# A change to a kernel

A Trainium2 kernel in raw Bass. Each change is traced through the code before it is run; then its result is given, and at the end why.

## The inputs

From the reference program:

~~~python
D_MODEL = 1024
BATCH = 1
SEQ = 256
DEPTH = 1
N_MEM = 256
HEAD_DIM = 64
FOX_HEADS = D_MODEL // HEAD_DIM
FOX_W = FOX_HEADS * HEAD_DIM
SB_HEADS = D_MODEL // HEAD_DIM
SB_W = SB_HEADS * HEAD_DIM
LRU_W = D_MODEL
LRU_BLOCKS = D_MODEL // HEAD_DIM
LRU_BW = LRU_W // LRU_BLOCKS
LRU_CONV = 4
LRU_C = 8.0
MEM_HEADS = 4
MEM_HD = D_MODEL // MEM_HEADS
MEM_W = MEM_HEADS * MEM_HD
N_BRANCH = 4
BRANCH_W = D_MODEL
D_FF = ((8 * D_MODEL // 3 + 255) // 256) * 256
FFN_CONV = 3
Q_BLOCK = 128
EPS = 1e-6
N_IN = 3 * FOX_W + FOX_HEADS + 2 * LRU_W + 3 * SB_W + MEM_W + N_BRANCH * D_MODEL
DEPTH_2 = 2
GRID_W = 64
CTX_LEN = 256
BRANCH_W_2 = 512
NA_HEADS = 8
NA_DH = BRANCH_W_2 // NA_HEADS
NA_WIN_R = 8
NA_WIN_C = 16
DA_HEADS = 4
DA_DH = 64
DA_VD = 2 * DA_DH
DA_QK = DA_HEADS * 2 * DA_DH
GM_GROUPS = 4
GM_CHUNK = 128
GM_GW = BRANCH_W_2 // GM_GROUPS
N_BRANCH_2 = 3
N_EXPERTS = 16
EC_CAPACITY = 2
EXPERT_FF = 1024
ROPE_THETA = 10000.0
ROPE_AXIS = DA_DH // 2
N_MOD = 6
def setup_inputs(seed=0):
    out = dict(first_inputs(seed))
    for name, value in second_inputs(seed + 1).items():
        if name != "x":
            out[name + "_2"] = value
    return out
def setup_inputs(seed=0):
    import zlib
    import numpy as np
    out = dict(_drawn_inputs(seed))
    spreads = {}
    factors = {'attn_norm_g': 5.416,
     'mem_norm_g': 8.0,
     'fox_q_norm_g': 8.0,
     'fox_k_norm_g': 8.0,
     'lru_conv_b': 4.619,
     'lru_b_a': 21.411,
     'lru_b_x': 8.0,
     'mem_q_norm_g': 8.0,
     'mem_k_norm_g': 8.0,
     'b_gate': 8.0,
     'ffn_norm_g': 4.198,
     'ffn_conv_b': 8.0,
     'g_norm1_2': 3.32,
     'g_norm2_2': 4.277,
     'na_rpb_2': 25.742,
     'da_lam_q1_2': 7.172,
     'da_lam_k1_2': 8.0,
     'da_lam_q2_2': 5.335,
     'da_lam_k2_2': 43.196,
     'da_subln_g_2': 25.078,
     'gm_ln_g_2': 5.86,
     'gm_ln_b_2': 8.0,
     'gm_b_s_2': 3.535}
    for name, (base, spread) in spreads.items():
        noise = np.random.default_rng([zlib.crc32(name.encode()), seed]).standard_normal(out[name].shape)
        drawn = base * np.exp(spread * noise) if base else spread * noise
        out[name] = jnp.asarray(drawn.astype(out[name].dtype))
    for name, factor in factors.items():
        out[name] = (out[name] * factor).astype(out[name].dtype)
    return out
~~~

## The kernel

This version passes the check below. Parts that the changes do not touch are left out, as marked.

~~~python
from contextlib import ExitStack, contextmanager
import numpy as np
import concourse.bass as bass
from concourse import mybir
F32 = mybir.dt.float32
F32R = mybir.dt.float32r
ACT = mybir.ActivationFunctionType
ALU = mybir.AluOpType
AX = mybir.AxisListType
P = 128
D = 1024
DC = D // P
T = 256
# ... lines 14 to 16 left out
FF = 2816
FC = FF // P
LAYERS = 2
BW = 512
BC = BW // P
NA_HEADS = BW // HD
EXPERTS = 16
CAP = 2 * T // EXPERTS
MODC = 6 * DC
GRID = 64
# ... lines 27 to 29 left out
R = 4
PIECE = 1024
WORDS = 2 * PIECE
AHEAD = 3
# ... lines 34 to 41 stand in the diff
                  ("sb_add", 2 * T), ("sb_neg", 2 * T), ("cos", T), ("sin", T), ("before", 2 * T),
                  ("slots", CAP), ("head_sum", DC * 16), ("row_sum", 4 * 16)):
    CONSTS[_name] = (_at, _at + _n)
# ... lines 45 to 55 left out
PAR2 = {}
# ... lines 57 to 59 left out
    PAR2[_name] = (_at, _at + _n)
    _at += _n
N_PAR2 = _at
N_PAR = max(N_PAR1, N_PAR2)
TILE = DC * 512
STREAM_WORDS = (6 + 4 + 6 + 6 + 16 + 2 + FC // 2) * TILE + FC * D \
# ... lines 66 to 71 stand in the diff
        self.p = 0
        self.s = 0
        self.g = 0
        self.i = None
        self.pieces_per = 0
# ... lines 77 to 79 left out
    def base(self, kind):
        return self.rounds.get(kind, 0)
    def add(self, kind, n):
        self.rounds[kind] = self.base(kind) + n
# ... lines 84 to 89 stand in the diff
        v = self.g // NB + k
        return v if self.i is None else v + self.i * self.banks_per
def one(i):
    return slice(i, i + 1) if isinstance(i, int) else bass.ds(i, 1)
def span(i, n):
    return slice(i * n, i * n + n) if isinstance(i, int) else bass.ds(i * n, n)
def build(nc, a, out):
    ctx = ExitStack()
    with ctx:
        sb = lambda name, shape: ctx.enter_context(nc.sbuf_tensor(name, shape, F32))
        sem = lambda name: ctx.enter_context(nc.semaphore(name))
        with ExitStack() as place:
            ring = place.enter_context(nc.sbuf_tensor("ring", [P, R, WORDS], F32))
# ... lines 103 to 106 left out
        A = ctx.enter_context(nc.sbuf_tensor("A", [P, 2, DC, 2 * T], F32R))
        AH, AL = A[:, 0], A[:, 1]
# ... lines 109 to 112 left out
        par = sb("par", [P, N_PAR])
        MOD = sb("MOD", [P, MODC, 2])
        gmod = sb("gmod", [P, DC, 2])
        small = sb("small", [P, 64])
        rowst = sb("rowst", [16, 2 * T])
        ps = ctx.enter_context(nc.psum_tensor("ps", [P, 8, 512], F32))
        def cst(name):
            lo, hi = CONSTS[name]
            return const[:, lo:hi]
        def p1(name, c=0, n=1):
            lo = PAR1[name][0] + c
            return par[:, lo:lo + n]
        def p2(name, c=0, n=1):
            lo = PAR2[name][0] + c
            return par[:, lo:lo + n]
        ident = cst("ident")
        ones = cst("ones")
        def wk(at, *shape):
            n = int(np.prod(shape))
            v = WK[:, at:at + n]
            if len(shape) == 1:
                return v
            names = "abcd"[:len(shape)]
            return v.rearrange(f"p ({' '.join(names)}) -> p {' '.join(names)}",
                               **{x: s for x, s in zip(names[1:], shape[1:])})
        def f32(x):
            return x.bitcast(F32)
        landed = [sem(f"landed{s}") for s in range(R)]
        hi_done = [sem(f"hi_done{j}") for j in range(4)]
        lo_done = [sem(f"lo_done{j}") for j in range(4)]
        piece_used = [sem(f"piece_used{j}") for j in range(4)]
        bank_full = [sem(f"bank_full{b}") for b in range(NB)]
        bank_free = [sem(f"bank_free{b}") for b in range(NB)]
# ... lines 146 to 152 left out
        pool_step = sem("pool_step")
# ... lines 154 to 168 left out
        sb_incl = sem("sb_incl")
        sb_logw = sem("sb_logw")
        sb_w = sem("sb_w")
        norm_sq = sem("norm_sq")
        norm_sd = sem("norm_sd")
        norm_r = sem("norm_r")
        x_hi = sem("x_hi")
# ... lines 176 to 188 stand in the diff
        lru_xc = sem("lru_xc")
        lru_ri = sem("lru_ri")
# ... lines 191 to 199 left out
        silu_c = sem("silu_c")
        split_c = sem("split_c")
# ... lines 202 to 206 left out
        aff_exp = sem("aff_exp")
        affinities = sem("affinities")
# ... lines 209 to 221 stand in the diff
            def __call__(self, ins):
                ins.then_inc(self.sem, 1)
                self.n += 1
                self.eng.wait_ge(self.sem, self.n if self.i is None else self.n + self.i * self.per)
        @contextmanager
        def loop(eng, cur, n, pieces=0, banks=0, steps=None, steps_per=0):
            assert pieces % (2 * R) == 0 and banks % NB == 0
            p0, g0, ahead = cur.p, cur.g, cur.s - cur.p
# ... lines 230 to 247 left out
        def split_hi(act, cur):
            j, slot, at = cur.s % 4, cur.s // 2 % R, cur.s % 2 * PIECE
            act.wait_ge(landed[slot], cur.piece_use(cur.s, 1, 16, 2 * R))
            if cur.s >= 4:
                act.wait_ge(piece_used[j], cur.piece_use(cur.s))
            nc.scalar.activation(piece_hi[:, j, :], ring[:, slot, at:at + PIECE], ACT.Copy).then_inc(hi_done[j], 1)
# ... lines 254 to 273 stand in the diff
            nc.tensor.matmul(out_, l[0], r[0], start=first, stop=False)
            nc.tensor.matmul(out_, l[0], r[1], start=False, stop=False)
            return nc.tensor.matmul(out_, l[1], r[0], start=False, stop=last)
        def bank_parts(pe, cur, parts, turn=False):
            b = cur.bank()
            if cur.g >= NB:
                pe.wait_ge(bank_free[b], cur.bank_use())
            for rows, at, n, pairs in parts:
                for k, (l, r) in enumerate(pairs):
                    if turn:
                        last = nc.tensor.transpose(ps[0:rows, b, at:at + n], l, r)
                    else:
                        last = nc.tensor.matmul(ps[0:rows, b, at:at + n], l, r,
                                                start=(k == 0), stop=(k == len(pairs) - 1))
            last.then_inc(bank_full[b], 1)
            cur.g += 1
        def read_bank(eng, cur, mine, op, piece=False):
            b = cur.bank()
            if mine:
                eng.wait_ge(bank_full[b], cur.bank_use(1))
                if piece:
                    eng.sem_inc(piece_used[cur.p % 4], 1)
                op(ps[:, b, :]).then_inc(bank_free[b], 1)
            cur.g += 1
            if piece:
                next_piece(eng, cur)
        def skip_fm(eng, cur, banks, kc=DC):
            for j in range(banks):
                read_bank(eng, cur, False, None, piece=(kc == DC or j % 2 == 1))
        def fm_banks(pe, cur, moving, n, banks, kc=DC, ready=None):
            for c in range(banks):
                b = cur.bank()
                if cur.g >= NB:
                    pe.wait_ge(bank_free[b], cur.bank_use())
                for k in range(kc):
                    block = c * kc + k
                    if block % 8 == 0:
                        hi, lo = piece_of(pe, cur)
# ... lines 312 to 314 left out
                    last = three(ps[:, b, 0:n], (hi[:, at], lo[:, at]), moving(k), k == 0, k == kc - 1)
# ... lines 316 to 338 left out
        def copies(eng, who, cur, dst, banks, n, scale=1.0, func=None, tm=False):
# ... lines 340 to 342 left out
                def op(bank, j=j):
                    if who == "act":
                        return nc.scalar.activation(dst(j), bank[:, 0:n], func or ACT.Copy, scale=scale)
                    return nc.vector.tensor_scalar(dst(j), bank[:, 0:n], scale, None, ALU.mult)
# ... lines 347 to 357 left out
        SQ = wk(0, DC, 2 * T)
# ... lines 359 to 361 left out
        def skip_banks(cur, n):
            cur.g += n
# ... lines 364 to 417 left out
            def product(r):
                pe.wait_ge(att_saved, CREDIT + base + r)
                for a, rows, col, pairs in at["pv"](r):
                    if a < len(chunks):
                        pe.wait_ge(att_copied, CREDIT + cbase + r * len(chunks) + a + 1)
                    for j, (l, m) in enumerate(pairs):
                        last = nc.tensor.matmul(ps[rows, 6 + col // 512, col % 512:col % 512 + T], l, m,
                                                start=(j == 0), stop=(j == len(pairs) - 1))
                last.then_inc(att_y, 1)
# ... lines 427 to 467 left out
            def save(r):
                act.wait_ge(att_y, CREDIT + base + r + 1)
                dst, src = at["save"](r)
                nc.scalar.activation(dst, src, ACT.Copy).then_inc(att_saved, 1)
# ... lines 472 to 534 left out
            def save(r):
                return y[:, r, y0:y0 + T], ps[:, 6, 0:T]
            return dict(n=n, nk=nk, diff=diff, bias=bias, qk=qk, pv=pv, save=save)
        YT = wk(6400 + 6144, 4, DC, T)
        QT, KT, VT = wk(6400, DC, T), wk(6400 + 2048, DC, T), wk(6400 + 4096, TT, D)
# ... lines 540 to 554 left out
                def op(bank, c=c):
                    dst = XT[:, c, col0:col0 + n]
                    if who == "act":
                        return nc.scalar.activation(dst, bank[:, 0:n], ACT.Copy)
                    return nc.vector.tensor_copy(dst, bank[:, 0:n])
                read_bank(eng, cur, (who == "act") == (c % 2 == 0), op)
        def main_norm_pe(pe, cur, n, split=True):
# ... lines 562 to 571 left out
        def main_norm_act(act, cur, steps, n, shift=None, split=True):
# ... lines 573 to 593 left out
        def main_norm_dve(dve, cur, steps, n, gain, shift=None, split=True):
# ... lines 595 to 631 left out
        def head_norm_pe(pe, cur, h, between=lambda: None):
# ... lines 633 to 647 left out
        def head_norm_act(act, cur, steps, h, after_squares=lambda: None, between=lambda: None):
# ... lines 649 to 657 left out
        def qk_written(eng, cur, behind=0):
            for g in (cur.g - behind - 2, cur.g - behind - 1):
                eng.wait_ge(bank_free[g % NB], g // NB + 1)
        def head_norm_dve(dve, cur, steps, h, between=lambda: None):
# ... lines 662 to 672 left out
                def op(bank, c=c):
                    for x, _, cols, gain, _ in h["parts"]:
                        ins = nc.vector.scalar_tensor_tensor(x[:, c, :], x[:, c, :], gain(c), bank[:, cols],
                                                             ALU.mult, ALU.mult)
                    return ins
# ... lines 678 to 685 left out
        def qk_pe(pe, cur, kq=0, kk=0, ready=None):
            fm_banks(pe, cur, in_a(kq)(T), T, DC, ready=ready)
            fm_banks(pe, cur, in_a(kk)(T), T, DC)
        def v_pe(pe, cur, kv=0):
            for _ in range(2):
                tm_tile(pe, cur, kv, TT)
        def qk_read(eng, who, cur, q_scale=1.0):
# ... lines 693 to 745 left out
        def sb_pe(pe, cur):
# ... lines 747 to 754 left out
            def sums(r):
                L = SB_L[r % 2]
# ... lines 757 to 836 left out
                def op(bank, c=c):
                    nc.scalar.activation(LR[:, c, :], bank[:, 0:T], ACT.Sigmoid, bias=p1("b_a", c))
                    return nc.scalar.activation(LI[:, c, :], bank[:, T:2 * T], ACT.Sigmoid, bias=p1("b_x", c))
# ... lines 840 to 883 left out
        def merge_loop(eng, cur, branches, kc, one_branch, steps=None, per=0):
# ... lines 885 to 911 left out
                        def op(bank, j=j):
                            b = {} if bias is None else {"bias": bias(i, 4 * h + j)}
                            return nc.scalar.activation(GATE[:, j, 0:n], bank[:, 0:n], ACT.Sigmoid, **b)
# ... lines 915 to 930 left out
                        def op(bank, j=j):
                            steps(nc.vector.tensor_tensor(GATE[:, j, 0:n], GATE[:, j, 0:n], bank[:, 0:n], ALU.mult))
                            m = MIXT[:, 4 * h + j, 0:n]
                            return nc.vector.tensor_tensor(m, m, GATE[:, j, 0:n], ALU.add)
# ... lines 935 to 948 left out
        def out_dve(dve, cur, n, gain=None):
# ... lines 950 to 953 left out
                    def op(bank, c=c):
                        if gain is None:
                            return nc.vector.tensor_tensor(XT[:, c, 0:n], XT[:, c, 0:n], bank[:, 0:n], ALU.add)
                        for st in range(n // T):
                            tok = slice(st * T, (st + 1) * T)
                            ins = nc.vector.scalar_tensor_tensor(XT[:, c, tok], bank[:, tok], gain(c, st),
                                                                 XT[:, c, tok], ALU.mult, ALU.add)
                        return ins
# ... lines 962 to 969 left out
        def up_loop(eng, cur, tile_, steps=None, per=0):
# ... lines 971 to 984 left out
        def up_dve(dve, cur, steps):
# ... lines 986 to 988 left out
            def tile_(n):
                for j in range(2):
                    f = FH[:, one(2 * n + j), :].squeeze(1)
                    def op(bank, j=j):
                        return nc.vector.tensor_copy(FG_RAW[:, j, :], bank[:, 0:T])
                    read_bank(dve, cur, True, op, piece=True)
                for j in range(2):
# ... lines 996 to 1003 left out
                    nc.vector.scalar_tensor_tensor(f[:, 2:T], FG_RAW[:, j, 0:T - 2], par1("ffn_w", 2 * n + j),
                                                   f[:, 2:T], ALU.mult, ALU.add).then_inc(conv_done, 1)
                    g = cur.g + j
                    dve.wait_ge(bank_full[g % NB], cur.bank_use(1 + g // NB - cur.g // NB))
                    dve.sem_inc(piece_used[cur.p % 4], 1)
# ... lines 1009 to 1011 left out
                    def op(bank, f=f):
                        return nc.vector.tensor_tensor(f, f, bank[:, 0:T], ALU.mult)
# ... lines 1014 to 1035 left out
            down_read(act, cur, None)
        def down_dve(dve, cur):
            split_x_dve(dve, cur, [(FH[:, s, :], FHR[:, 0, s, :], FHR[:, 1, s, :]) for s in FGROUPS])
# ... lines 1039 to 1117 stand in the diff
            steps(nc.vector.tensor_scalar(gmod[:, :, :], MOD[:, which * DC:(which + 1) * DC, :], 1.0, None, ALU.add))
            steps(nc.vector.tensor_tensor(gmod[:, :, :], gmod[:, :, :], gb, ALU.mult))
        def proj2_pe(pe, cur, nq, ready=None, between=lambda: None):
# ... lines 1121 to 1124 left out
        def proj2_read(eng, who, cur, nq, between=lambda: None):
# ... lines 1126 to 1145 left out
                    def op(bank, c=c):
                        return nc.vector.tensor_tensor(ROT[:, c, :], bank[:, 0:T], cst("sin"), ALU.mult)
# ... lines 1148 to 1196 left out
        def gmlp_mix_pe(pe, cur, tt, layer):
# ... lines 1198 to 1201 left out
            for m in range(tt):
                g = cur.g - tt
                pe.wait_ge(bank_free[g % NB], g // NB + 1)
                bank_parts(pe, cur, [(P, c * P, P, [(GU[:, m, c * P:(c + 1) * P], ident)]) for c in range(BC)], turn=True)
        def gmlp_mix_dve(dve, cur, steps, tt):
            for m in range(tt):
                def op(bank, m=m):
                    for g in range(4):
                        u = GU[:, m, g * P:(g + 1) * P]
                        ins = nc.vector.scalar_tensor_tensor(u, bank[:, g * P:(g + 1) * P], p2("b_s", g), u,
                                                             ALU.add, ALU.mult)
                    return ins
                read_bank(dve, cur, True, op)
            skip_banks(cur, tt)
        def gmlp_mix_act(act, cur, tt):
            skip_banks(cur, tt)
# ... lines 1218 to 1224 stand in the diff
        PH = wk(18432, 4, EXPERTS * CAP)
# ... lines 1226 to 1235 stand in the diff
            tt = 2 * st
            wr = p2("w_router", 0, DC * 16).rearrange("p (k e) -> p k e", k=DC)
            bank_parts(pe, cur, [(P, m * 16, 16, [(HF[:, k, m * P:(m + 1) * P], wr[:, k, :]) for k in range(DC)])
# ... lines 1239 to 1243 left out
            pe.wait_ge(affinities, cur.base("route") + 1)
            bank_parts(pe, cur, [(16, m * P, P, [(AFF[:, m, :], ident)]) for m in range(tt)], turn=True)
            g = cur.g - 1
            pe.wait_ge(bank_free[g % NB], g // NB + 1)
            for e in range(EXPERTS):
                bank_parts(pe, cur, [(P, 0, st * T, [(sel[:, e, :], AFFT[:, 0:st * T])])])
            pe.wait_ge(onehot, 2 * cur.base("route") + 1)
# ... lines 1251 to 1256 left out
            pe.wait_ge(onehot, 2 * cur.base("route") + 2)
# ... lines 1258 to 1262 left out
        def route_act(act, cur, steps, st):
            tt = 2 * st
            act.wait_ge(aff_logits, cur.base("route") + 1)
# ... lines 1266 to 1272 left out
            for m in range(tt):
                if m == 0:
                    act.wait_ge(bank_free[(cur.g - 1) % NB], (cur.g - 1) // NB + 1)
                nc.scalar.activation(H2_HI[:, m, :], H2[:, m, :], ACT.Copy).then_inc(h2_hi, 1)
# ... lines 1277 to 1283 stand in the diff
                        GT[:, s, 2 * half:2 * half + 2, :], bank.rearrange("p (g t) -> p g t", g=2), ACT.Copy))
            cur.add("route", 1)
        def route_pool(pool, cur, st):
            for m in range(2 * st):
# ... lines 1288 to 1293 stand in the diff
            aux = AUX[:, 0:tt]
            wide = lambda x: x.unsqueeze(2).to_broadcast([P, tt, 16])
            g = cur.g
            dve.wait_ge(bank_full[g % NB], g // NB + 1)
# ... lines 1298 to 1301 left out
            dve.wait_ge(aff_exp, cur.base("route") + 1)
            steps(nc.vector.tensor_reduce(aux, aff, AX.X, ALU.add))
            steps(nc.vector.reciprocal(aux, aux))
            nc.vector.tensor_tensor(aff, aff, wide(aux), ALU.mult).then_inc(affinities, 1)
            dve.wait_ge(affinities, cur.base("route") + 1)
            skip_banks(cur, 2 * tt + 1)
            before = cst("before").rearrange("p (m t) -> p m t", m=2)
            for e in range(EXPERTS):
                if e >= 2:
                    dve.wait_ge(bank_free[(cur.g - 2) % NB], (cur.g - 2) // NB + 1)
                def op(bank, e=e):
                    for s in range(st):
                        for m in range(2):
                            row, av = bank[:, s * T:(s + 1) * T], AFF[:, 2 * s + m, e:e + 1]
# ... lines 1316 to 1324 left out
            dve.wait_ge(bank_free[(cur.g - 1) % NB], (cur.g - 1) // NB + 1)
# ... lines 1326 to 1328 left out
            ph = PH.rearrange("p m (e s) -> p m e s", e=EXPERTS)
            for m in range(tt):
                ins = nc.vector.tensor_tensor(one_hot[:, m], slots, RANKS[:, 0, m, :].unsqueeze(2).to_broadcast([P, EXPERTS, CAP]),
                                              ALU.is_equal)
# ... lines 1333 to 1339 stand in the diff
            for m in range(tt):
                ins = nc.vector.tensor_tensor(ph[:, m], f32(one_hot[:, m]), AFF[:, m, :].unsqueeze(2).to_broadcast([P, EXPERTS, CAP]),
                                              ALU.mult)
# ... lines 1343 to 1481 stand in the diff
                                     for s in range(st)])
        def scatter_dve(dve, cur, st):
            for c in range(DC):
                def op(bank, c=c):
                    for s in range(st):
                        tok = slice(s * T, (s + 1) * T)
                        ins = nc.vector.scalar_tensor_tensor(XT[:, c, tok], bank[:, tok], MOD[:, 5 * DC + c, s:s + 1],
                                                             XT[:, c, tok], ALU.mult, ALU.add)
                    return ins
# ... lines 1491 to 1509 left out
        def _(sp):
            def load(t, j):
                sp.dma_start(ring[:, j, :], a["stream"][one(t)].rearrange("a p w -> (a p) w")).then_inc(landed[j], 16)
# ... lines 1513 to 1518 left out
            with sp.Fori(0, N_SLOTS // R - 1) as i:
                for j in range(R):
                    q = 2 * j + 1
                    sp.wait_ge(piece_used[q % 4], i * 2 + (q // 4 + 1))
# ... lines 1523 to 1796 left out
        def _(pool):
# ... lines 1798 to 1822 left out
            pool.dma_start(par[:, 0:N_PAR2], a["par2"][0]).then_inc(loads, 16)
# ... lines 1824 to 1826 left out
            for layer in range(LAYERS):
# ... lines 1828 to 1846 left out
                barrier(pool, cur)
                barrier(pool, cur)
# ... lines 1849 to 1855 stand in the diff
                if layer < LAYERS - 1:
                    pool.dma_start(par[:, 0:N_PAR2], a["par2"][layer + 1]).then_inc(loads, 16)
# ... lines 1858 to 1864 left out
def _rows(w):
    return w.reshape(-1, P, w.shape[1]).transpose(1, 0, 2)
def _stream(x):
    parts = []
    def put(w):
        parts.append(w.reshape(P, -1))
    def tm(w, lo, hi):
        w = _rows(w)
        for c in range(lo, hi, 512):
            put(w[:, :, c:c + 512])
# ... lines 1875 to 1892 left out
    fm(x["w_out"][0], 0, D)
    for j in range(FC // 2):
        fm(x["w_up"][0], j * 256, (j + 1) * 256)
# ... lines 1896 to 1902 stand in the diff
        for n in range(3):
            for h in range(2):
                lo = 8 * BW + n * D + h * 512
                fm(w, lo, lo + 512)
# ... lines 1907 to 1917 stand in the diff
    for w in parts:
        while w.shape[1]:
# ... lines 1920 to 1923 left out
def _constants():
# ... lines 1925 to 1930 left out
    row = (i[:, None] + P * np.arange(2)[None, :])
# ... lines 1932 to 1938 left out
    place = np.where((f < 32)[:, None], (t // GRID)[None, :], (t % GRID)[None, :]).astype(np.float32)
# ... lines 1940 to 1956 left out
    for name, (lo, hi) in CONSTS.items():
# ... lines 1958 to 1961 left out
def _params(table, values, n):
    par = np.zeros((P, n), np.float32)
    for name, (lo, hi) in table.items():
# ... lines 1965 to 2022 left out
~~~

## The check

Each version is built for the chip and then run in the instruction-level simulator with its race detector on. The run must end, and the outputs must be finite and agree with the reference within bounds. A version can fail by a data race, a semaphore race, a deadlock, NaN or inf, wrong values, a read of memory that it has not written, or a refusal by the build. The simulator fills memory that was never written with NaN and refuses most reads of bytes that still belong to an earlier tile. The race detector takes semaphore waits and drains, with what follows from them, as order. Queue order serves between TensorE's matmuls and transposes, except in the row-tile case below; on another engine it does not order a compute instruction's write after an earlier compute instruction's read, whatever the distance. It also counts as data races, when nothing orders them, two engines on one PSUM bank and 32-partition quadrant, reads included; two matmuls from different row tiles of one tiling mode into one bank and quadrant; and two Pool instructions in which different Q7 cores both read or both write the same 16 partitions, the cores being counted from each operand's start partition. A wait on an engine's compute instruction covers its earlier compute instructions. Most reads of SBUF or PSUM bytes last written under another tensor's name are refused, padding included.

## Change 1, to the kernel above

~~~diff
--- before.py
+++ after.py
@@ -34,8 +34,6 @@
 NB = 8
 CREDIT = 4
 WK_WORDS = 20736
-XS_CHUNK = 3 * 64
-XS_WORDS = DC * XS_CHUNK
 CONSTS = {}
 _at = 0
 for _name, _n in (("ident", P), ("tri", P), ("ones", P), ("swap", P), ("causal", 2 * T),
@@ -66,6 +64,17 @@
     + LAYERS * ((12 + 8) * TILE + 3 * 2 * (TILE + BC * 512) + (2 + 6 * EXPERTS) * TILE)
 N_SLOTS = STREAM_WORDS // WORDS + 2
 assert STREAM_WORDS % WORDS == 0
+ADA_PIECES = 12 * TILE // PIECE
+EXPERT_PIECES = 6 * TILE // PIECE
+PIECES = STREAM_WORDS // PIECE
+LAYER_PIECES = (PIECES - ((6 + 4 + 6 + 6 + 16 + 2 + FC // 2) * TILE + FC * D) // PIECE) // LAYERS
+RAW = np.zeros(PIECES + 64, bool)
+for _l in range(LAYERS):
+    _lo = PIECES - (LAYERS - _l) * LAYER_PIECES
+    RAW[_lo:_lo + ADA_PIECES] = True
+    RAW[_lo + LAYER_PIECES - EXPERTS * EXPERT_PIECES:_lo + LAYER_PIECES] = True
+RAW_BEFORE = np.concatenate([[0], np.cumsum(RAW)])
+assert ADA_PIECES % 8 == 0 and EXPERT_PIECES % 8 == 0
 class Cursor:
     def __init__(self, who):
         self.who = who
@@ -84,6 +93,9 @@
     def piece_use(self, piece, k=0, unit=1, period=4):
         v = unit * (piece // period + k)
         return v if self.i is None else v + self.i * (unit * (self.pieces_per // period))
+    def split_use(self, piece, k=0):
+        v = (piece - int(RAW_BEFORE[piece])) // 4 + k
+        return v if self.i is None else v + self.i * (self.pieces_per // 4)
     def bank(self):
         return self.g % NB
     def bank_use(self, k=0):
@@ -176,13 +188,12 @@
         x_lo = sem("x_lo")
         y_hi = sem("y_hi")
         y_lo = sem("y_lo")
-        moe_staged = sem("moe_staged")
         moe_h = sem("moe_h")
+        moe_g = sem("moe_g")
         moe_silu = sem("moe_silu")
         moe_hid = sem("moe_hid")
         moe_turned = sem("moe_turned")
         moe_copied = sem("moe_copied")
-        moe_split = sem("moe_split")
         moe_y = sem("moe_y")
         moe_saved = [sem(f"moe_saved{h}") for h in range(2)]
         lam_prod = sem("lam_prod")
@@ -209,13 +220,13 @@
         h2_hi = sem("h2_hi")
         h2_lo = sem("h2_lo")
         onehot = sem("onehot")
+        no_context = sem("no_context")
         conv_done = sem("conv_done")
         silu_done = sem("silu_done")
         gate_used = sem("gate_used")
         looped = [att_scores, att_nmax, att_read, att_exp, att_probs, att_turned, att_copied,
                   att_y, att_saved, sb_y, sb_saved, sb_z, sb_abs, sb_ln, sb_l,
-                  sb_incl, sb_logw, sb_w, moe_staged, moe_h, moe_silu, moe_hid, moe_turned, moe_copied,
-                  moe_split, moe_y, *moe_saved]
+                  sb_incl, sb_logw, sb_w]
         class Steps:
             def __init__(self, eng, sem):
                 self.eng, self.sem, self.n, self.i, self.per = eng, sem, 0, None, 0
@@ -254,20 +265,40 @@
             cur.s += 1
         def split_lo(dve, cur):
             j, slot, at = cur.s % 4, cur.s // 2 % R, cur.s % 2 * PIECE
-            dve.wait_ge(hi_done[j], cur.piece_use(cur.s, 1))
+            dve.wait_ge(hi_done[j], cur.split_use(cur.s, 1))
             nc.vector.tensor_tensor(ring_lo[:, slot, at:at + PIECE], ring[:, slot, at:at + PIECE],
                                     f32(piece_hi[:, j, :]), ALU.subtract).then_inc(lo_done[j], 1)
             cur.s += 1
         def next_piece(eng, cur, n=1):
             for _ in range(n):
                 cur.p += 1
+                if RAW[cur.s]:
+                    cur.s += 1
+                    continue
                 if cur.who == "act":
                     split_hi(eng, cur)
                 if cur.who == "dve":
                     split_lo(eng, cur)
+        def raw_piece(pe, cur):
+            slot, at = cur.p // 2 % R, cur.p % 2 * PIECE
+            assert RAW[cur.p]
+            pe.wait_ge(landed[slot], 16 * (cur.p // (2 * R) + 1))
+            cur.p += 1
+            return ring[:, slot, at:at + PIECE]
+        def raw_used(ins, cur):
+            ins.then_inc(piece_used[(cur.p - 1) % 4], 1)
+        def past_raw(eng, cur, n):
+            cur.p += n
+            while cur.s < cur.p + AHEAD:
+                if RAW[cur.s]:
+                    cur.s += 1
+                elif cur.who == "act":
+                    split_hi(eng, cur)
+                else:
+                    split_lo(eng, cur)
         def piece_of(pe, cur):
             j, slot, at = cur.p % 4, cur.p // 2 % R, cur.p % 2 * PIECE
-            pe.wait_ge(lo_done[j], cur.piece_use(cur.p, 1))
+            pe.wait_ge(lo_done[j], cur.split_use(cur.p, 1))
             cur.p += 1
             return piece_hi[:, j, :], ring_lo[:, slot, at:at + PIECE]
         def three(out_, l, r, first, last):
@@ -1039,79 +1070,70 @@
             def read(c):
                 return lambda bank: nc.vector.tensor_tensor(XT[:, c, 0:T], XT[:, c, 0:T], bank[:, 0:T], ALU.add)
             down_read(dve, cur, read)
-        cs = small[:, 40:56].rearrange("p (k s) -> p k s", k=DC)
-        AF = A.rearrange("p a k t -> p (a k t)")
-        ROWS = wk(0, 4, 512)
-        def split_place(at):
-            v = AF[:, at:at + XS_WORDS].rearrange("p (k c) -> p k c", k=DC)
-            return v[:, :, 0:64], v[:, :, 64:128]
-        def stationary(at, k):
-            at = at + k * XS_CHUNK
-            return AF[:, at:at + P], AF[:, at + 64:at + 64 + P]
-        CS_HI, CS_LO = split_place(0)
-        def rows_tile(pe, cur, xs, bank):
-            for j in range(4):
-                hi, lo = piece_of(pe, cur)
-                for q in range(2):
-                    k, w = 2 * j + q, slice(q * 512, q * 512 + 512)
-                    last = three(ps[:, bank, :], xs(k), (hi[:, w], lo[:, w]), k == 0, k == DC - 1)
-                if j < 3:
-                    last.then_inc(piece_used[(cur.p - 1) % 4], 1)
-            return last
+        ROWS = wk(0, 3, 512)
+        CS = wk(2048, DC, 32)
         def ada_pe(pe, cur):
             pe.wait_ge(split_c, cur.base("ada") + 1)
-            with loop(pe, cur, 3, pieces=16, banks=8):
-                rows_in = {}
-                def product(j):
-                    b = cur.bank()
-                    if cur.g >= NB:
-                        pe.wait_ge(bank_free[b], cur.bank_use())
-                    rows_tile(pe, cur, lambda k: stationary(0, k), b).then_inc(bank_full[b], 1)
-                    rows_in[j] = b, cur.bank_use(1)
-                    cur.g += 1
-                def turn(j):
-                    b, use = rows_in[j]
-                    pe.wait_ge(bank_free[b], use)
-                    bank_parts(pe, cur, [(P, 2 * c, 2, [(ROWS[0:2, j, c * P:(c + 1) * P], ident[0:2, 0:2])])
-                                         for c in range(4)])
-                product(0)
-                for j in range(1, 4):
-                    product(j)
-                    turn(j - 1)
-                turn(3)
+            filled = []
+            def product(g):
+                b = cur.bank()
+                if cur.g >= NB:
+                    pe.wait_ge(bank_free[b], cur.bank_use())
+                for k in range(DC):
+                    if k == 1 and g > 0:
+                        pe.wait_ge(bank_free[filled[g - 1][0]], filled[g - 1][1])
+                    for q in range(4):
+                        if q % 2 == 0:
+                            piece = raw_piece(pe, cur)
+                        last = nc.tensor.matmul(ps[32 * q:32 * q + 32, b, :], CS[:, k, :],
+                                                piece[:, q % 2 * 512:q % 2 * 512 + 512], start=(k == 0), stop=(k == DC - 1))
+                        if q % 2 == 1 and (k, q) != (DC - 1, 3):
+                            raw_used(last, cur)
+                last.then_inc(bank_full[b], 1)
+                filled.append((b, cur.bank_use(1)))
+                cur.g += 1
+            def turn(g):
+                b, use = filled[g]
+                pe.wait_ge(bank_free[b], use)
+                bank_parts(pe, cur, [(P, c * P, P, [(ROWS[:, g, c * P:(c + 1) * P], ident)]) for c in range(4)], turn=True)
+            product(0)
+            product(1)
+            turn(0)
+            product(2)
+            turn(1)
+            turn(2)
             cur.add("ada", 1)
         def ada_act(act, cur, layer):
             act.wait_ge(loads, 16 * LOADS["par"][layer])
-            nc.scalar.activation(cs, p2("c", 0, 2 * DC).rearrange("p (k s) -> p k s", k=DC), ACT.Silu)\
-                .then_inc(silu_c, 1)
-            act.wait_ge(silu_c, 2 * cur.base("ada") + 1)
-            nc.scalar.activation(CS_HI[:, :, 0:2], cs, ACT.Copy).then_inc(silu_c, 1)
-            with loop(act, cur, 3, pieces=16, banks=8):
-                for _ in range(16):
-                    next_piece(act, cur)
-                skip_banks(cur, 8)
+            act.wait_ge(silu_c, cur.base("ada") + 1)
+            nc.scalar.activation(CS[:, :, 0:2], p2("c", 0, 2 * DC).rearrange("p (k s) -> p k s", k=DC), ACT.Silu)\
+                .then_inc(split_c, 1)
+            skip_banks(cur, 6)
+            past_raw(act, cur, ADA_PIECES)
             cur.add("ada", 1)
         def ada_dve(dve, cur, steps, layer):
+            nc.vector.memset(CS[:, :, :], 0.0).then_inc(silu_c, 1)
             dve.wait_ge(loads, 16 * LOADS["par"][layer])
-            dve.wait_ge(silu_c, 2 * cur.base("ada") + 2)
-            nc.vector.tensor_tensor(CS_LO[:, :, 0:2], cs, f32(CS_HI[:, :, 0:2]), ALU.subtract).then_inc(split_c, 1)
-            with loop(dve, cur, 3, pieces=16, banks=8) as i:
-                def rows(j):
-                    next_piece(dve, cur, 3)
-                    read_bank(dve, cur, True, lambda bank: nc.vector.tensor_copy(ROWS[0:2, j, :], bank[0:2, :]),
-                              piece=True)
-                def add_bias(j):
-                    def op(bank):
-                        lo = i * 16 + 4 * j
-                        b = par[:, bass.ds(lo + PAR2["b_ada"][0], 4)].unsqueeze(2).to_broadcast([P, 4, 2])
-                        return nc.vector.tensor_tensor(MOD[:, bass.ds(lo, 4), :],
-                                                       bank[:, 0:8].rearrange("p (c s) -> p c s", c=4), b, ALU.add)
-                    read_bank(dve, cur, True, op)
-                rows(0)
-                for j in range(1, 4):
-                    rows(j)
-                    add_bias(j - 1)
-                add_bias(3)
+            pieces = ADA_PIECES // 3
+            def rows(g):
+                cur.p += pieces
+                dve.wait_ge(bank_full[cur.bank()], cur.bank_use(1))
+                dve.sem_inc(piece_used[(cur.p - 1) % 4], 1)
+                read_bank(dve, cur, True, lambda bank: nc.vector.tensor_copy(ROWS[:, g, :], bank))
+            def add_bias(g):
+                def op(bank):
+                    lo = PAR2["b_ada"][0] + 16 * g
+                    b = par[:, lo:lo + 16].rearrange("p (q c) -> p c q", q=4).unsqueeze(3).to_broadcast([P, 4, 4, 2])
+                    mod = MOD[:, 16 * g:16 * g + 16, :].rearrange("p (q c) s -> p c q s", q=4)
+                    return nc.vector.tensor_tensor(mod, bank.rearrange("p (c q r) -> p c q r", c=4, q=4)[:, :, :, 0:2], b, ALU.add)
+                read_bank(dve, cur, True, op)
+            rows(0)
+            rows(1)
+            add_bias(0)
+            rows(2)
+            add_bias(1)
+            add_bias(2)
+            past_raw(dve, cur, 0)
             cur.add("ada", 1)
         def gmod_dve(dve, steps, g, which):
             gb = p2(g, 0, DC).unsqueeze(2).to_broadcast([P, DC, 2])
@@ -1218,7 +1240,7 @@
             for m in range(tt):
                 read_bank(act, cur, True, lambda bank, m=m: nc.scalar.activation(
                     Y2[:, 2, :, m * P:(m + 1) * P], bank.rearrange("p (c t) -> p c t", c=BC), ACT.Copy))
-        XIN = wk(0, DC, 2, EXPERTS * CAP)
+        XIN = wk(0, DC, EXPERTS, 2, CAP)
         YE = wk(8192, 2, 4, D)
         H2 = wk(8192, 4, D)
         GT = wk(16384, 2, 4, T)
@@ -1226,10 +1248,8 @@
         AFF = small[:, 0:64].rearrange("p (m e) -> p m e", m=4)
         H2_HI, H2_LO = (A[:, j].rearrange("p k t -> p (k t)").rearrange("p (m d) -> p m d", m=4) for j in range(2))
         ONE = WKR[:, 18432:18432 + 4 * EXPERTS * CAP].rearrange("p (m e) -> p m e", m=4)
-        XS_AT = [0, XS_WORDS]
-        HIDT_AT = 2 * XS_WORDS
-        HIDT_HI, HIDT_LO = split_place(HIDT_AT)
-        SG, HID = wk(18432, 2, 512), wk(18432 + 1024, 2, 512)
+        HID, SG = wk(18432, 2, 512), wk(18432 + 1024, 512)
+        HIDT = wk(18432 + 1536, 4, P)
         CMP, RANKS, AUX = wk(16384, 2, 8, T), wk(4096, 2, 4, EXPERTS), wk(4224, 8)
         AFFT = rowst
         def route_pe(pe, cur, st):
@@ -1277,7 +1297,8 @@
             skip_banks(cur, EXPERTS)
             for s in range(st):
                 for c in range(DC):
-                    read_bank(act, cur, c % 2 == 0, lambda bank, s=s, c=c: nc.scalar.activation(XIN[:, c, s, :], bank, ACT.Copy))
+                    read_bank(act, cur, c % 2 == 0, lambda bank, s=s, c=c: nc.scalar.activation(
+                        XIN[:, c, :, s, :], bank.rearrange("p (e i) -> p e i", e=EXPERTS), ACT.Copy))
             for s in range(st):
                 for half in range(2):
                     read_bank(act, cur, True, lambda bank, s=s, half=half: nc.scalar.activation(
@@ -1288,6 +1309,10 @@
                 pool.wait_ge(h2_hi, cur.base("h2") + m + 1)
                 nc.gpsimd.tensor_tensor(H2_LO[:, m, :], H2[:, m, :], f32(H2_HI[:, m, :]), ALU.subtract).then_inc(h2_lo, 1)
             cur.add("h2", 2 * st)
+            if st == 1:
+                pool.wait_ge(onehot, 2 * cur.base("route") + 1)
+                nc.gpsimd.memset(XIN[:, :, :, 1, :], 0.0).then_inc(no_context, 1)
+            cur.add("route", 1)
         def route_dve(dve, cur, steps, st):
             tt = 2 * st
             aff = AFF[:, 0:tt, :]
@@ -1333,7 +1358,8 @@
             ins.then_inc(onehot, 1)
             for s in range(st):
                 for c in range(DC):
-                    read_bank(dve, cur, c % 2 == 1, lambda bank, s=s, c=c: nc.vector.tensor_copy(XIN[:, c, s, :], bank))
+                    read_bank(dve, cur, c % 2 == 1, lambda bank, s=s, c=c: nc.vector.tensor_copy(
+                        XIN[:, c, :, s, :], bank.rearrange("p (e i) -> p e i", e=EXPERTS)))
             for b in range(NB):
                 last = cur.g - 1 - (cur.g - 1 - b) % NB
                 dve.wait_ge(bank_full[b], last // NB + 1)
@@ -1343,139 +1369,97 @@
             ins.then_inc(onehot, 1)
             skip_banks(cur, 2 * st)
             cur.add("route", 1)
-        HB = [0, 2]
-        def experts(eng, cur, one_expert, steps=None, per=0):
-            with loop(eng, cur, EXPERTS // 4, pieces=96, steps=steps, steps_per=per) as i:
-                for j in range(4):
-                    one_expert(i, j, cur.base("moe") + j + i * 4)
+        ROWS_E = 2 * CAP
+        def halves_pe(pe, cur, lhs, bank, k):
+            piece = raw_piece(pe, cur)
+            for n in range(2):
+                last = nc.tensor.matmul(ps[64 * n:64 * n + 64, bank, :], lhs, piece[:, n * 512:n * 512 + 512],
+                                        start=(k == 0), stop=(k == DC - 1))
+            if k < DC - 1:
+                raw_used(last, cur)
+            return last
+        def experts_pe(pe, cur, st):
+            e0 = cur.base("moe")
+            if st == 1:
+                pe.wait_ge(no_context, 1)
+            for e in range(EXPERTS):
+                n = e0 + e
+                h1, h3 = 2 * (e % 2), 2 * (e % 2) + 1
+                if n >= 2:
+                    pe.wait_ge(moe_hid, n - 1)
+                for k in range(DC):
+                    if k == 3 and e > 0:
+                        pe.wait_ge(moe_saved[0], n)
+                    last = halves_pe(pe, cur, XIN[:, k, e].rearrange("p s i -> p (s i)"), h1, k)
+                last.then_inc(moe_h, 1)
+                for k in range(DC):
+                    if k == 3:
+                        pe.wait_ge(moe_silu, n + 1)
+                    last = halves_pe(pe, cur, XIN[:, k, e].rearrange("p s i -> p (s i)"), h3, k)
+                last.then_inc(moe_g, 1)
+                pe.wait_ge(moe_hid, n + 1)
+                if n >= 2:
+                    pe.wait_ge(moe_copied, n - 1)
+                for c in range(4):
+                    last = nc.tensor.transpose(ps[:, 4 + e % 2, c * P:(c + 1) * P], HID[:, e % 2, c * P:(c + 1) * P], ident)
+                last.then_inc(moe_turned, 1)
+                pe.wait_ge(moe_copied, n + 1)
+                if n >= 2:
+                    pe.wait_ge(moe_saved[0], n - 1)
+                    pe.wait_ge(moe_saved[1], n - 1)
+                for k in range(DC):
+                    at = k // 4 * 64
+                    last = halves_pe(pe, cur, HIDT[:, k % 4, at:at + 64], 6 + e % 2, k)
+                last.then_inc(moe_y, 1)
             cur.add("moe", EXPERTS)
-        def experts_pe(pe, cur, st):
-            rows = CAP * st
-            def turn(e, h):
-                pe.wait_ge(moe_hid, CREDIT + 2 * e + h + 1)
-                pe.wait_ge(moe_split, CREDIT + 2 * e + h - 1)
-                for c in range(4):
-                    last = nc.tensor.matmul(ps[:, 4 + h, c * rows:(c + 1) * rows],
-                                            HID[0:rows, h, c * P:(c + 1) * P], ident[0:rows, 0:rows],
-                                            start=True, stop=True)
-                last.then_inc(moe_turned, 1)
-            def down(n, j):
-                hi, lo = piece_of(pe, cur)
-                for q in range(2):
-                    k, w = 2 * j + q, slice(q * 512, q * 512 + 512)
-                    last = three(ps[:, 6 + n, :], stationary(HIDT_AT, k), (hi[:, w], lo[:, w]), k == 0, k == DC - 1)
-                if j < 3:
-                    last.then_inc(piece_used[(cur.p - 1) % 4], 1)
-                else:
-                    last.then_inc(moe_y, 1)
-            def one_expert(i, j, e):
-                xs = lambda k: stationary(XS_AT[j % 2], k)
-                pe.wait_ge(moe_staged, CREDIT + e + 1)
-                for h in range(2):
-                    pe.wait_ge(moe_hid, CREDIT + 2 * e + h - 1)
-                    rows_tile(pe, cur, xs, HB[h]).then_inc(piece_used[(cur.p - 1) % 4], 1)
-                    if h == 1:
-                        turn(e, 0)
-                    rows_tile(pe, cur, xs, HB[h] + 1).then_inc(moe_h, 1)
-                pe.wait_ge(moe_split, CREDIT + 2 * e + 1)
-                pe.wait_ge(moe_saved[0], CREDIT + e)
-                down(0, 0)
-                down(0, 1)
-                turn(e, 1)
-                pe.wait_ge(moe_saved[1], CREDIT + e)
-                down(1, 0)
-                down(1, 1)
-                pe.wait_ge(moe_split, CREDIT + 2 * e + 2)
-                down(0, 2)
-                down(0, 3)
-                down(1, 2)
-                down(1, 3)
-            experts(pe, cur, one_expert)
+        def save_expert(e, s, half, copy):
+            row = CAP * (e % 4)
+            return copy(YE[row:row + CAP, s, e // 4, half * 512:half * 512 + 512],
+                        ps[64 * half + CAP * s:64 * half + CAP * (s + 1), 6 + e % 2, :])
         def experts_act(act, cur, st):
-            rows = CAP * st
-            def silu(e, h):
-                act.wait_ge(moe_h, CREDIT + 2 * e + h + 1)
-                act.sem_inc(piece_used[(cur.p - 1) % 4], 1)
-                act.wait_ge(moe_hid, CREDIT + 2 * e + h - 1)
-                nc.scalar.activation(SG[0:rows, h, :], ps[0:rows, HB[h], :], ACT.Silu).then_inc(moe_silu, 1)
-            def copy_turned(e, h):
-                act.wait_ge(moe_turned, CREDIT + 2 * e + h + 1)
-                act.wait_ge(moe_y, CREDIT + 2 * e)
-                nc.scalar.activation(HIDT_HI[:, 4 * h:4 * h + 4, 0:rows],
-                                     ps[:, 4 + h, 0:4 * rows].rearrange("p (c s) -> p c s", c=4), ACT.Copy)\
-                    .then_inc(moe_copied, 1)
-            def one_expert(i, j, e):
-                next_piece(act, cur, 7)
-                cur.p += 1
-                silu(e, 0)
-                split_hi(act, cur)
-                next_piece(act, cur, 5)
-                copy_turned(e, 0)
-                next_piece(act, cur, 2)
-                cur.p += 1
-                silu(e, 1)
-                split_hi(act, cur)
-                next_piece(act, cur, 1)
-                copy_turned(e, 1)
-                next_piece(act, cur, 6)
-                cur.p += 1
-                act.wait_ge(moe_y, CREDIT + 2 * e + 2)
-                act.sem_inc(piece_used[(cur.p - 1) % 4], 1)
+            e0, p0 = cur.base("moe"), cur.p
+            def save(e):
+                act.wait_ge(moe_y, e0 + e + 1)
                 for s in range(st):
-                    ins = nc.scalar.activation(YE[CAP * j:CAP * (j + 1), s, one(i), 512:1024],
-                                               ps[CAP * s:CAP * (s + 1), 7:8, :], ACT.Copy)
+                    ins = save_expert(e, s, 1, lambda to, of: nc.scalar.activation(to, of, ACT.Copy))
                 ins.then_inc(moe_saved[1], 1)
-                split_hi(act, cur)
-            experts(act, cur, one_expert)
+            for e in range(EXPERTS):
+                n = e0 + e
+                act.wait_ge(moe_h, n + 1)
+                act.sem_inc(piece_used[(p0 + 24 * e + 7) % 4], 1)
+                if n >= 1:
+                    act.wait_ge(moe_hid, n)
+                nc.scalar.activation(SG, ps[:, 2 * (e % 2), :], ACT.Silu).then_inc(moe_silu, 1)
+                if e > 0:
+                    save(e - 1)
+                act.wait_ge(moe_turned, n + 1)
+                if n >= 1:
+                    act.wait_ge(moe_y, n)
+                nc.scalar.activation(HIDT, ps[:, 4 + e % 2, :].rearrange("p (c s) -> p c s", c=4), ACT.Copy).then_inc(moe_copied, 1)
+            save(EXPERTS - 1)
+            past_raw(act, cur, EXPERTS * EXPERT_PIECES)
+            cur.add("moe", EXPERTS)
         def experts_dve(dve, cur, st):
-            rows = CAP * st
-            def gate(e, h):
-                dve.wait_ge(moe_silu, CREDIT + 2 * e + h + 1)
-                dve.wait_ge(moe_turned, CREDIT + 2 * e + h - 1)
-                nc.vector.tensor_tensor(HID[0:rows, h, :], SG[0:rows, h, :], ps[0:rows, HB[h] + 1, :], ALU.mult)\
-                    .then_inc(moe_hid, 1)
-            def split_turned(e, h):
-                dve.wait_ge(moe_copied, CREDIT + 2 * e + h + 1)
-                k = slice(4 * h, 4 * h + 4)
-                nc.vector.tensor_tensor(HIDT_LO[:, k, 0:rows],
-                                        ps[:, 4 + h, 0:4 * rows].rearrange("p (c s) -> p c s", c=4),
-                                        f32(HIDT_HI[:, k, 0:rows]), ALU.subtract).then_inc(moe_split, 1)
-            def one_expert(i, j, e):
-                next_piece(dve, cur, 7)
-                gate(e, 0)
-                next_piece(dve, cur, 6)
-                split_turned(e, 0)
-                next_piece(dve, cur, 2)
-                gate(e, 1)
-                next_piece(dve, cur, 2)
-                split_turned(e, 1)
-                next_piece(dve, cur, 4)
-                cur.p += 1
-                dve.wait_ge(moe_y, CREDIT + 2 * e + 1)
-                dve.sem_inc(piece_used[(cur.p - 1) % 4], 1)
+            e0, p0 = cur.base("moe"), cur.p
+            def save(e):
+                dve.wait_ge(moe_y, e0 + e + 1)
+                dve.sem_inc(piece_used[(p0 + 24 * e + 23) % 4], 1)
                 for s in range(st):
-                    ins = nc.vector.tensor_copy(YE[CAP * j:CAP * (j + 1), s, one(i), 0:512],
-                                                ps[CAP * s:CAP * (s + 1), 6:7, :])
+                    ins = save_expert(e, s, 0, nc.vector.tensor_copy)
                 ins.then_inc(moe_saved[0], 1)
-                split_lo(dve, cur)
-                next_piece(dve, cur, 2)
-            experts(dve, cur, one_expert)
-        def experts_pool(pool, cur, steps, st):
-            def one_expert(i, j, e):
-                pool.wait_ge(moe_h, CREDIT + 2 * e - 2)
-                hi, lo = split_place(XS_AT[j % 2])
-                place = bass.ds(i * (4 * CAP) + j * CAP, CAP)
-                for s in range(st):
-                    ins = nc.gpsimd.tensor_copy(hi[:, :, CAP * s:CAP * (s + 1)], XIN[:, :, s, place])
-                steps(ins)
-                pool.sem_inc(pool_step, 1)
-                steps.n += 1
-                for s in range(st):
-                    to = slice(CAP * s, CAP * (s + 1))
-                    ins = nc.gpsimd.tensor_tensor(lo[:, :, to], XIN[:, :, s, place], f32(hi[:, :, to]), ALU.subtract)
-                ins.then_inc(moe_staged, 1)
-                cur.p += 24
-            experts(pool, cur, one_expert, steps=steps, per=8)
+            for e in range(EXPERTS):
+                n = e0 + e
+                if e > 0:
+                    save(e - 1)
+                dve.wait_ge(moe_g, n + 1)
+                dve.sem_inc(piece_used[(p0 + 24 * e + 15) % 4], 1)
+                dve.wait_ge(moe_silu, n + 1)
+                if n >= 2:
+                    dve.wait_ge(moe_turned, n - 1)
+                nc.vector.tensor_tensor(HID[:, e % 2, :], SG, ps[:, 2 * (e % 2) + 1, :], ALU.mult).then_inc(moe_hid, 1)
+            save(EXPERTS - 1)
+            past_raw(dve, cur, EXPERTS * EXPERT_PIECES)
+            cur.add("moe", EXPERTS)
         def scatter_pe(pe, cur, st):
             for c in range(DC):
                 bank_parts(pe, cur, [(P, s * T, T, [(YE[:, s, g, c * P:(c + 1) * P], GT[:, s, g, :]) for g in range(4)])
@@ -1849,7 +1833,7 @@
                 barrier(pool, cur)
                 route_pool(pool, cur, n // T)
                 barrier(pool, cur)
-                experts_pool(pool, cur, steps, n // T)
+                cur.p += EXPERTS * EXPERT_PIECES
                 barrier(pool, cur)
                 barrier(pool, cur)
                 n_loads += 4
@@ -1896,7 +1880,9 @@
         fm(x["w_up"][0], FF + j * 256, FF + (j + 1) * 256)
     fm(x["w_down"][0], 0, D)
     for l in range(LAYERS):
-        tm(x["w_ada_2"][l], 0, 6 * D)
+        w = _rows(x["w_ada_2"][l])
+        for c in range(0, 6 * D, 2048):
+            put(w[:, :, c:c + 2048])
         w = x["w_in_2"][l]
         for at, f in ((4, fm), (0, fm), (1, tm), (5, fm), (2, fm), (3, tm), (6, tm), (7, tm)):
             f(w, at * BW, (at + 1) * BW)
@@ -1907,11 +1893,8 @@
                 fm(x["w_branch_2"][l, n], h * 512, h * 512 + 512)
         fm(x["w_out_2"][l], 0, D)
         for e in range(EXPERTS):
-            for h in range(2):
-                tm(x["w_e1_2"][l, e], h * 512, h * 512 + 512)
-                tm(x["w_e3_2"][l, e], h * 512, h * 512 + 512)
-            for h in range(2):
-                tm(x["w_e2_2"][l, e][h * 512:(h + 1) * 512], 0, D)
+            for name in ("w_e1_2", "w_e3_2", "w_e2_2"):
+                put(_rows(x[name][l, e]))
     assert sum(w.shape[1] for w in parts) == STREAM_WORDS, (sum(w.shape[1] for w in parts), STREAM_WORDS)
     stream = np.zeros((N_SLOTS, P, WORDS), np.float32)
     at = 0
~~~

### Trace

1. Hunks in order.
- XS constants go. RAW, RAW_BEFORE, ADA_PIECES and EXPERT_PIECES arrive.
- `split_use` replaces `piece_use` for `hi_done`/`lo_done`.
- `moe_staged` and `moe_split` go; `moe_g` and `no_context` arrive; the moe semaphores leave `looped`.
- `next_piece` skips raw pieces; `raw_piece`, `raw_used` and `past_raw` are new.
- ada: CS at WK 2048..2304, ROWS at WK 0..1536, four 32-row column tiles per bank, 6 banks unrolled.
- XIN becomes [k, e, s, i]; HID, SG and HIDT sit at WK 18432..20480.
- Pool zeroes half of XIN when st is 1.
- Experts are unrolled on banks 0..7, and Pool leaves that phase.
- The stream packing changes.

2. Piece counts. TILE is 4096, so ada takes 48 pieces and an expert 24. The first block takes 51*4 + 22 = 226. A layer is 48 + 32 + 36 + 8 + 384 = 508, so PIECES is 1242 and the first `_lo` is 226. RAW covers 226..273 and 350..733, then 734..781 and 858..1241. This matches the order of the `put` calls.

3. Do split counts survive the gaps? Every raw block has a multiple of 4 pieces, so `s - RAW_BEFORE[s]` keeps its residue modulo 4. The quotient counts earlier split pieces of that residue. At s = 274 it is (274-48)//4 = 56; residue 2 below 226 holds 2, 6, .., 222, which is 56 pieces. It agrees, and PE uses the same formula.

4. Can a hardware loop split ahead into a raw block? The merge is followed by `fm(w_out_2)` with 8 plain pieces, and lookahead is 3. Before 226 stands w_down, 22 pieces, which the `pieces % (2 * R)` assertion bars as one loop; its loop body is not printed. After ada the plain pieces precede every loop. No crossing is shown.

5. End of stream. `past_raw` ends at p = 1242 and splits 1242..1244. N_SLOTS supplies 4 padding pieces. The wait for 1244 is `piece_used[0]` >= 311, met by piece 1240. It closes.

6. Raw landing and refill. `16 * (cur.p // (2 * R) + 1)` for piece 226 gives 464, slot 1; the 29th fill is 29*16 = 464. SP waits only on odd pieces. Deferred pieces (ada 15, 31, 47; expert 7, 15, 23) are odd globally because all starts are even. PE completes matmuls in order, so the wait for an odd piece covers its even neighbour.

7. Can different increments meet one `piece_used` value? Ada: piece 15 is incremented by DVE before the ROWS copy, whose `bank_free` PE awaits at k = 1 of the next product, before piece 19. Expert: ACT increments for 7, then signals `moe_silu`; PE waits for it at k = 3, before 11. DVE increments for 15 before `moe_hid`, which PE awaits before the down pieces, so before 19. DVE increments for 23 before `moe_saved[0]`; PE waits `moe_saved[0] >= n` at k = 3, before 27. After ada, piece 51 needs a split that DVE makes after its last increment. All are ordered.

8. ada banks: PE issues product 0, 1, turn 0, product 2, turn 1, 2; DVE reads rows 0, 1, bias 0, rows 2, bias 1, 2. ACT skips 6. Same order. Later code works from g and `g // NB`, so an offset of 6 changes no printed formula.

9. ada values: q selects 512 columns of 2048. ROWS row 32q+s transposes to bank column c*128+32q+s, so output chunk 16g+4q+c. Both `(q c)` views of par and MOD say that. CS columns 2..31 are zeroed by DVE before `silu_c`, ACT writes 0..1, and PE waits `split_c`. No unwritten column is read. The add has three free dimensions on each operand with one PSUM input, which the VectorE may take.

10. Does the early memset of CS overwrite a live reader? The preceding down or scatter banks are read by DVE, so PE has finished those. The boundary lines are left out. Likewise for SQ over ROWS and CS afterwards; ROWS lay under SQ already, and CS is read no later than the last turn of ROWS.

11. Column tiles. Outputs start at 0/32/64/96 for M = 32 and 0/64 for M = 64, K = 128. The Trainium skill's PSUM page puts written bits and their clearing per bank and 32-partition quadrant, so one half's start leaves the other's sum alone. All are one row tile, so no row-tile clash arises.

12. Expert banks and buffers, n = 0, 1, 2, 15.
- Banks 0..3: n = 2 waits `moe_hid` >= 1, which follows silu 0 and gate 0.
- SG: ACT waits `moe_hid` >= n.
- HID: DVE waits `moe_turned` >= n-1, so n = 2 waits for turn 0.
- Banks 4/5: PE waits `moe_copied` >= n-1.
- HIDT: ACT waits `moe_y` >= n.
- Banks 6/7: both `moe_saved` >= n-1.
- n = 15 repeats this, and both readers save expert 15 after the loop.

13. Is there a cycle? PE in h1 of expert 1 waits for DVE's save(0), which needs only `moe_y` 1, already issued. ACT then takes silu 1 and save(0), then the turned copy. PE's down of expert 2 needs save(0) on ACT, done in trip 1. No cycle. ACT's `past_raw` in ada blocks on PE and on the landed loads, and PE needs nothing more from ACT there. CREDIT is absent from all moe waits, consistent with leaving `looped`.

14. Expert values: HID row 64n+r holds hidden n*512+c*128+p. HIDT[:, k%4, 64*(k//4):+64] gives hidden chunk k, matching the w_e2 row block k. Saved rows 64*half+32*s go to YE partition 32*(e%4), group e//4, as before. SG ends at 19968, where HIDT begins; HIDT ends at 20480 < 20736.

15. st = 1. Does Pool's memset hit RANKS at 4096..4223? It waits `onehot` >= 2*base+1, which follows the DVE instructions reading RANKS. Pool's own "route" count now advances each layer. The later DVE product reads only one_hot and AFF. ACT and DVE write s = 0 bytes, disjoint. PE waits `no_context`. PE's HF reads precede banks that DVE has waited for. It closes.

16. Names: the raw weights are written and read as `ring`; XIN, HID, HIDT and CS are written and read under WK. The split in place touches no raw piece. Semaphore total is unchanged, two out and two in.

17. No fault was met. The riskiest access is the refill of deferred raw pieces by three engines' increments, closed by `moe_silu`, `moe_hid` and `moe_saved[0]` before the next piece of that residue. What remains is in the boundary lines not printed. The forecast is a pass.

Verdict before the run: it passes the check (chance of passing: 77 in 100).

### Result

The version passed the check.

## Why change 1 passed

A near version failed with a semaphore race:

~~~text
SemaphoreRace: PE (I-4737) increments semaphore 113:piece_used1 from 61 to 62 and is not ordered after SP (I-19656)'s wait for it >= 61, which can be met by DVE (I-17411) (incremented it to 61) and also by this update: on hardware the wait may pass after either.
~~~

From that version to this one:

~~~diff
--- before.py
+++ after.py
@@ -1081,4 +1081,6 @@
                     pe.wait_ge(bank_free[b], cur.bank_use())
                 for k in range(DC):
+                    if k == 1 and g > 0:
+                        pe.wait_ge(bank_free[filled[g - 1][0]], filled[g - 1][1])
                     for q in range(4):
                         if q % 2 == 0:
@@ -1115,8 +1117,8 @@
             pieces = ADA_PIECES // 3
             def rows(g):
-                cur.p += pieces - 1
+                cur.p += pieces
+                dve.wait_ge(bank_full[cur.bank()], cur.bank_use(1))
+                dve.sem_inc(piece_used[(cur.p - 1) % 4], 1)
                 read_bank(dve, cur, True, lambda bank: nc.vector.tensor_copy(ROWS[:, g, :], bank))
-                dve.sem_inc(piece_used[cur.p % 4], 1)
-                cur.p += 1
             def add_bias(g):
                 def op(bank):
@@ -1387,7 +1389,11 @@
                     pe.wait_ge(moe_hid, n - 1)
                 for k in range(DC):
+                    if k == 3 and e > 0:
+                        pe.wait_ge(moe_saved[0], n)
                     last = halves_pe(pe, cur, XIN[:, k, e].rearrange("p s i -> p (s i)"), h1, k)
                 last.then_inc(moe_h, 1)
                 for k in range(DC):
+                    if k == 3:
+                        pe.wait_ge(moe_silu, n + 1)
                     last = halves_pe(pe, cur, XIN[:, k, e].rearrange("p s i -> p (s i)"), h3, k)
                 last.then_inc(moe_g, 1)
~~~

The riskiest place is the refill count. SP waits on `piece_used`, and a raw piece may be released by PE (`raw_used`), DVE or ACT.

The near message shows the danger. The value 61 on `piece_used1` fits piece 241, the last piece of ada product 0, released by DVE. PE's step to 62 fits piece 245, at `k == 1` of product 1. Nothing ordered PE's increment after DVE's or after SP's wait for 61, so either could meet that wait. That rule is the message's own. The message names no source line; the ada match comes from these counts.

Two edits close it. DVE now runs `dve.sem_inc(piece_used[(cur.p - 1) % 4], 1)` before the ROWS copy that raises `bank_free`. PE waits `pe.wait_ge(bank_free[filled[g - 1][0]], filled[g - 1][1])` at `k == 1`, before it reaches piece 245. In the near version the increment followed the copy, so a `bank_free` wait alone would not have covered it.

The expert waits do the same. `moe_silu` orders expert piece 7 before 11, and `moe_saved[0]` orders piece 23 before 27. Piece 15 before 19 is held by `pe.wait_ge(moe_hid, n + 1)`, which stands outside the lines that differ. What the near version would do in the experts alone is not run.

On a chip. No chip run of this version is shown, and a pass in the simulator leaves that open.

The trace in hindsight. The forecast was right. Step 7 decided it: it asked whether different increments can meet one value, and ordered ada piece 15 before 19 and expert pieces 7, 15 and 23 before 11, 19 and 27. The near message confirms the hazard in one of these pairs, by the counts ada's first. Steps 4, 8 and 10 rest partly on lines left out: the loop boundaries, later bank arithmetic, and the last readers before the CS memset. Step 15 also leans on the unprinted place of HF. The pass settles these doubts for the simulator.

To carry over. When releases of one counted semaphore are spread over several engines and a wait counts only some of them, check for each handover that the signal on which the next incrementing engine waits covers the earlier increment, and that this wait precedes the next increment, or else that the next increment is ordered after the wait that counts the earlier one.
